# A change to a kernel

A Trainium2 kernel in raw Bass. Each change is traced through the code before it is run; then its result is given, and at the end why.

## The inputs

From the reference program:

~~~python
D_MODEL = 1024
BATCH = 1
SEQ = 128
DEPTH = 2
DEC_BATCH = 1
DEC_SEQ = 256
PAST_LEN = 128
GRID_W = 64
N_MIXERS = 2
N_MLSTM_LAYERS = (DEPTH + 1) // 2
N_ATTN_LAYERS = DEPTH // 2
EPS = 1e-6
M_HEADS = 4
M_DQK = D_MODEL // (2 * M_HEADS)
M_DV = D_MODEL // M_HEADS
M_CHUNK = 128
M_CONV_W = 3
M_QK_DIM = 2 * M_HEADS * M_DQK
M_V_DIM = M_HEADS * M_DV
M_IN_DIM = M_QK_DIM + M_V_DIM + M_V_DIM + 4 * M_HEADS
M_F_BIAS_LO = 3.0
M_F_BIAS_HI = 6.0
A_HEADS = 16
A_KV_HEADS = 4
A_HEAD_DIM = D_MODEL // A_HEADS
A_ROPE_AXIS = A_HEAD_DIM // 2
ROPE_THETA = 10000.0
Q_BLOCK = 128
A_QKV_DIM = (A_HEADS + 2 * A_KV_HEADS) * A_HEAD_DIM
P_HEADS = 8
P_NKEYS = 128
P_NEXPERTS = P_NKEYS * P_NKEYS
P_DKEY = 256
P_TOPK = 16
P_TOKEN_BLOCK = 128
kernel_name = 'hybrid_mlstm_gqa_peer_diffusion_step'
~~~

The reference program's inputs, by name, type and shape:

~~~text
x_prompt: float32 [1, 128, 1024]
x_sample: float32 [1, 256, 1024]
state_mlstm_C: float32 [1, 1, 2, 4, 128, 256]
state_mlstm_n: float32 [1, 1, 2, 4, 128]
state_mlstm_m: float32 [1, 1, 2, 4]
cache_attn_k: float32 [1, 1, 4, 128, 64]
cache_attn_v: float32 [1, 1, 4, 128, 64]
c: float32 [1, 1024]
c_ctx: float32 [1024]
ada_w: float32 [2, 1024, 6144]
ada_b: float32 [2, 6144]
norm_g: float32 [2, 2, 1024]
final_g: float32 [1024]
mlstm_w_in: float32 [1, 1024, 3088]
mlstm_conv_w: float32 [1, 3, 1024]
mlstm_conv_b: float32 [1, 1024]
mlstm_gate_b: float32 [1, 16]
mlstm_head_g: float32 [1, 1024]
mlstm_w_out: float32 [1, 1024, 1024]
attn_w_qkv: float32 [1, 1024, 1536]
attn_q_g: float32 [1, 64]
attn_k_g: float32 [1, 64]
attn_w_out: float32 [1, 1024, 1024]
peer_w_q: float32 [2, 1024, 2048]
peer_subkeys: float32 [2, 8, 2, 128, 128]
peer_u: float32 [2, 16384, 1024]
peer_v: float32 [2, 16384, 1024]
~~~

## The kernel

This version passes the check below. Parts that the changes do not touch are left out, as marked.

~~~python
import concourse.bass as bass
from concourse import mybir
from contextlib import ExitStack
import numpy as np
F32 = mybir.dt.float32
U32 = mybir.dt.uint32
ALU = mybir.AluOpType
ACT = mybir.ActivationFunctionType
AX = mybir.AxisListType
P = 128
D = 1024
KC = D // P
EPS = 1e-6
DEPTH = 2
MH, DQK, DV = 4, 128, 256
KSCALE = DQK ** -0.5
AH, AKV, HD = 16, 4, 64
ASCALE = HD ** -0.5
QKV = (AH + 2 * AKV) * HD
PH, NKEYS, TOPK = 8, 128, 16
NSETS = 2 * PH
EXPERTS = NKEYS * NKEYS
SLOTS = PH * TOPK
GS = 2
GROUPS = SLOTS // GS
QUARTERS = 4
QH = PH // QUARTERS
RING = 7
AHEAD = 8
WC = 256
HALF = KC // 2
WRING = 5
BANKS = 6
NEG = -1.0e30
PAIRS = [(0, 1, 16), (1, 3, 8), (4, 4, 3), (8, 8, 1)]
assert all(j < w for i0, n, w in PAIRS for i in range(i0, i0 + n) for j in range(TOPK) if (i + 1) * (j + 1) <= TOPK)
NPAIRS = sum(n * w for _, n, w in PAIRS)
PAIR_STARTS = np.cumsum([0] + [w for _, n, w in PAIRS for _ in range(n)])[:TOPK]
PACK = 64
SIDE_PLACES = [(0, 1, 3, 4, 5), (1, 3, 5), (1, 3, 5), (0, 1, 3, 4, 5), (1, 3, 5), (1, 3, 5)]
FIRST_STAGES = (18, 44, 58)
FIRST_SIDE = [(1, 3, 5), (0, 1, 3, 4, 5), tuple(range(RING)), (0, 1, 3, 4, 5)]
BLOCKS = {"P": [0], "S": [1, 2]}
COND = [0, 1, 1]
# ... lines 45 to 51 left out
NSMALL = _at
DEALS = {
# ... lines 54 to 57 left out
    def norm(l, w, g):
        for b in BLOCKS[g]:
            yield ("NORM", l, w, b)
            yield ("NT", l, w, b)
# ... lines 62 to 80 left out
    def attention(g):
        nb = len(BLOCKS[g])
        yield from norm(1, 0, g)
        yield from (("AQKV", g, 0), ("AQKV", g, 1), ("AN", g, 0), ("AQKV", g, 2), ("AN", g, 1), ("AN", g, 2))
        yield from (("AT", g, b) for b in range(nb))
        yield from ((k, g, b, kv) for b in range(nb) for kv in range(AKV) for k in ("AS", "AP", "AV"))
        yield ("T2", 1, g)
        yield from (("OUT", 1, g, h) for h in range(2))
    def choice(l, g, b, quarters, queries):
        quarters = list(quarters)
        if queries:
            yield ("PQ", l, g, quarters[0])
        for n, q in enumerate(quarters):
            yield ("PS", l, g, b, q)
            if queries and n + 1 < len(quarters):
                yield ("PQ", l, g, quarters[n + 1])
            yield from ((k, l, g, b, q) for k in ("PT", "PC", "PG"))
    def cost(s):
        both = "S" in s
        return {"MLQK": 13, "MLV": 13, "MLO": 7, "OUT": 13, "PQ": 13, "AQKV": 13, "AS": 4, "AP": 5, "AV": 5, "MR": 3, "MC": 1}.get(s[0], 0) / (2 - both) \
            or {"MLD": 4, "MLW": 4, "MLA": 4, "MLB": 4, "MLE": 5, "MLC": 3, "MLK": 2, "MLU": 5, "MLG": 5, "MLH": 4, "MLM": 3, "MLN": 3, "PS": 4, "PC": 5, "PG": 7, "PT": 5, "AN": 8, "CONV": 6, "NT": 4}.get(s[0], 6)
# ... lines 102 to 131 left out
    def cell(kinds, d):
        return [(k, "P", d, 0) for k in kinds]
    def mod(l, q):
        for j in range(4):
            yield ("MR", l, q, j)
            if j:
                yield ("MC", l, q, j - 1)
        yield ("MC", l, q, 3)
    def among(steps, extra):
        steps, extra = list(steps), list(extra)
        places = [n for n, s in enumerate(steps) if s[0] not in ("PQ", "OUT", "T2", "PS", "NORM")]
        done = 0
        for n, s in enumerate(steps):
            yield s
            upto = sum(m <= n for m in places) * len(extra) // len(places)
            yield from extra[done:upto]
            done = upto
# ... lines 149 to 166 left out
    quarter = {q: [(k, 0, "P", 0, q) for k in ("PT", "PC", "PG")] for q in others}
# ... lines 168 to 178 left out
PLAN = list(plan())
FIRST_SCORES = ("PS", 0, "P", 0, 0)
# ... lines 181 to 183 left out
    order, i = [], 0
    while i < len(PLAN):
        if PLAN[i][0] in late and PLAN[i + 1][0] == "GROUPS":
# ... lines 187 to 243 left out
    def cols(w, first, n, per):
        return [(w[first + j], per * (j + 1) - 1) for j in range(n)]
# ... lines 246 to 263 left out
EARLY = WRING + 2 * RING * GS
# ... lines 265 to 268 left out
        for src, last in weight_tiles(s, A):
# ... lines 270 to 277 left out
ACT_ENDS = ("INIT", "CONV")
IDLE = {"P": ("INIT", "MLK", "NORM", "CONV", "MLN", "MLM", "PT", "PC", "PG", "AN", "FIN", "YOUT", "CACHE"), "A": ("MC", "MLH", "MLC", "MLK", "MLM", "PT", "PC", "OUT", "FIN", "AP", "AV"),
        "D": ("INIT", "MLC", "MR", "MLQK", "MLO", "PQ", "AQKV", "T2", "CACHE", "GATE", "FG")}
def dve_ends(s):
    return s[0] in ("MLV", "MLH", "MLE", "MLM", "OUT", "PT", "PC", "PG", "AN", "FIN", "YOUT", "NORM") \
        or (s[0] == "MC" and s[2] in (1, 4) and s[3] == 3)
def needed(i, who):
    s = PLAN[i]
    def after(*kinds):
        return max(j for j in range(i) if PLAN[j][0] in kinds) + 1
# ... lines 288 to 338 left out
DIAGS = [(ring, j) for j in range(GS) for ring in range(RING) if j < GS - 1 or not all(ring in p for p in SIDE_PLACES)]
def has_side(order, ring, g):
    if order == 0:
        return ring in FIRST_SIDE[sum(g >= n for n in FIRST_STAGES)]
    return ring in SIDE_PLACES[order]
def side_sums(n):
    return sum(has_side(g // GROUPS, g % RING, g % GROUPS) for g in range(n))
def trunk(nc, A, O):
    ctx = ExitStack()
    with ctx:
        def sb(name, shape, dt=F32):
            return ctx.enter_context(nc.sbuf_tensor(name, shape, dt))
        def sem(name):
            return ctx.enter_context(nc.semaphore(name))
# ... lines 353 to 360 left out
        gate = sb("gate", [P, 3, SLOTS])
        act_in = sb("act_in", [P, RING, GS])
        act_out = sb("act_out", [P, RING, GS])
        wv = sb("wv", [P, RING, GS])
        cs = sb("cs", [P, KC, 32])
        side = sb("side", [P, D])
# ... lines 367 to 370 left out
        ARENA = 8220
        arena = sb("arena", [P, ARENA])
        def cst(name):
            a, n = SMALL[name]
            return small[:, a:a + n]
# ... lines 376 to 382 left out
        def area(at, *shape):
            n = 1
            for v in shape:
                n *= v
            assert at + n <= ARENA, (at, shape)
            a = arena[:, at:at + n]
            if len(shape) == 2:
                a = a.rearrange("p (a b) -> p a b", b=shape[1])
            if len(shape) == 3:
                a = a.rearrange("p (a b c) -> p a b c", b=shape[1], c=shape[2])
            return a, at + n
# ... lines 394 to 400 left out
        W = xn[:, 0:512].rearrange("p (h n) -> p h n", n=P)
        WT = xn[:, 512:1024].rearrange("p (h n) -> p h n", n=P)
# ... lines 403 to 406 left out
        def normed(s):
            return xb[:, 1, :] if s[1:3] == (0, 0) and s[3] > 0 else xn
# ... lines 409 to 413 left out
        def squares_of(part, nb):
            return (xn if part == 2 else area(D + 2 * QKV + part * D, D)[0])[:, 0:nb * (512 if part < 2 else 256)]
# ... lines 416 to 427 left out
        def cols(a, n):
            return st[:, a:a + n]
# ... lines 430 to 440 left out
        def cell(g, d):
            if (g, d) != ("P", 1):
                return (W, WT, Cst, rall, nMp, t12, ae, dww, dw)
            second = [side[:, 8 * i:8 * i + n] for i, n in enumerate((4, 4, 8, 8, 8, 8))]
            return (hm[:, 1, 0:512].rearrange("p (h n) -> p h n", n=P), hm[:, 1, 512:1024].rearrange("p (h n) -> p h n", n=P),
                    va[:, 1], *second)
        def carries(s):
            return ("MLC", *s[1:]) in PLAN
        def weighed_keys(g, d):
            return diag[:].rearrange("p a b -> p (a b)")[:, 512 * d:512 * d + 512].rearrange("p (h n) -> p h n", n=P) if g == "P" else W
        def opened(g, b, h):
            return va[:, 1, h, 0:DV] if b else xb[:, 1, h * DV:(h + 1) * DV]
        def shared(g, d):
            return 0 if g == "P" else d
# ... lines 455 to 458 left out
        acc = ctx.enter_context(nc.psum_tensor("acc", [P, D], F32))
        banks = [ctx.enter_context(nc.psum_tensor(f"bank{i}", [P, 512], F32)) for i in range(BANKS)]
# ... lines 461 to 467 left out
        act_step, dve_step = sem("act_step"), sem("dve_step")
# ... lines 469 to 478 left out
        dots, gelus, weighted, diags, summed = sem("dots"), sem("gelus"), sem("weighted"), sem("diags"), sem("summed")
        side_summed, side_zero = sem("side_summed"), sem("side_zero")
        sum_read, y_done, stored = sem("sum_read"), sem("y_done"), sem("stored")
        def places(who):
            owner, seen = [], {}
            place = {"first": 0, "chain": 0}
            before, held = [], 0
            total = {"A": 0, "D": 0, "acts": 0, "dves": 0}
            for s in PLAN:
                before.append((len(owner), total["A"], total["D"] - held, total["acts"], total["dves"]))
                shared = len(s) > 2 and s[1:3] == ("P", 0)
                held += {"MLD": 1, "MLW": len(psum_tiles(s)) - 1, "MLA": shared - 1, "MLC": len(psum_tiles(s)), "MLK": shared - 1}.get(s[0], 0)
                for e in psum_tiles(s):
                    total[e] += 1
                    owner.append((e, total[e]))
                total["acts"] += s[0] in ACT_ENDS
                total["dves"] += dve_ends(s)
            def begin(i):
                place["first"] = before[i][0]
                s = PLAN[i]
                if s[0] in (*IDLE[who], "GROUPS") or (s[0] == "PS" and who == "A" and s[4]) \
                        or (s[0] == "MLU" and who == "A") or s[0] == "STATE" or (s[0] == "NORM" and who == "A" and s[3] == 2) \
                        or (s[0] in ("MLD", "MLB", "MLE") and who == "A" and s[1] == "P"):
                    return 0, 0, 0, 0, 0
                counts = before[needed(i, who)]
                return (0, counts[1], 0, 0, 0) if s[0] == "PS" and who == "P" else counts
            def of(step):
                return before[PLAN.index(step)][0] - place["first"]
            def tile(j):
                return banks[(place["first"] + j) % BANKS]
            def full(j):
                return place["first"] + j + 1
            def by(j):
                return freed[owner[place["first"] + j][0]]
            def emptied(j):
                return owner[place["first"] + j][1]
            def next_of(sem, k=1):
                key = id(sem)
                seen[key] = seen.get(key, 0) + k
                return seen[key]
            def one():
                place["chain"] += 1
                return 1
            def noted():
                return place["chain"]
            return begin, of, tile, full, by, emptied, next_of, one, noted
        def weight_place(i):
            if i < WRING:
                return wt[:, i, :]
            row, half = divmod(i - WRING, 2)
            return rows[:, row, half * HALF * WC:(half + 1) * HALF * WC]
        def tok(b):
            return slice(b * P, (b + 1) * P)
        GORDER = [(0, 0), (0, 1), (0, 2), (1, 0), (1, 1), (1, 2)]
        def run_groups(eng, s, body, last_ones):
            _, l, b, lo, hi = s
            order = GORDER.index((l, b))
            base = order * GROUPS
            def straight(g0, g1):
                for g in range(g0, g1):
                    n = base + g
                    body(order, n, g * GS, n % RING, n // RING, g, False)
            g = min(max(lo + 1, 3), hi)
            body(order, base + lo, lo * GS, (base + lo) % RING, (base + lo) // RING, lo, True)
            straight(lo + 1, g)
            whole = (hi - g) // RING
            if whole >= 2:
                assert order > 0
                with eng.Fori(0, whole) as i:
                    for k in range(RING):
                        n = base + g + k
                        body(order, i * RING + n, i * (RING * GS) + (g + k) * GS, n % RING, i + n // RING, None, False)
                g += whole * RING
            straight(g, hi)
            if hi == GROUPS:
                last_ones(order, base + GROUPS)
        block = ctx.enter_context(nc.Block())
        @block.sync
        def _(sp):
            sp.dma_start(small[:], A["small"]).then_inc(inputs_in, 16)
            for n, (src, place, turn, free) in enumerate(loads):
                if n == 4:
                    sp.dma_start(x[:, 0, :], A["x_prompt"][0]).then_inc(prompt_in, 16)
                if n == EARLY:
                    sp.dma_start(x[:, 1:3, :], A["x_sample"][0].rearrange("(b p) n -> p b n", p=P)).then_inc(sample_in, 16)
                if free:
                    sp.wait_ge(tile_full, free)
                sp.dma_start(weight_place(place)[:, 0:src.shape[1]], src).then_inc(w_in[place], 16)
        @block.gpsimd
        def _(pool):
            for n, (l, b) in enumerate(GORDER):
                for g in range(n * GROUPS, (n + 1) * GROUPS):
                    if g % (GROUPS // QUARTERS) == 0:
                        pool.wait_ge(experts_chosen, g // (GROUPS // QUARTERS) + 1)
                    if g >= RING:
                        pool.wait_ge(summed, g - RING + 1)
                        if side_sums(g - RING + 1):
                            pool.wait_ge(side_summed, side_sums(g - RING + 1))
                    for j in range(GS):
                        r = (g % RING) * GS + j
                        slot = (g - n * GROUPS) * GS + j
                        if g < RING:
                            pool.wait_ge(tile_full, max(last_use[WRING + 2 * r], last_use[WRING + 2 * r + 1]))
                        nc.gpsimd.indirect_dma_start(
                            out=rows[:, r, :], out_offset=None, in_=A["uv"],
                            in_offset=bass.IndirectOffsetOnAxis(ap=eidx[:, b, slot:slot + 1], axis=0))\
                            .then_inc(rows_in[r], 16)
        @block.tensor
        def _(pe):
            begin, of, tile, full, by, emptied, next_of, one, noted = places("P")
            used = [0]
            def open_tile(j):
                if full(j) > BANKS:
                    pe.wait_ge(by(j - BANKS), emptied(j - BANKS))
                return tile(j)
            def mm(out, lhsT, rhs, start, stop):
                return nc.tensor.matmul(out, lhsT, rhs, start=start, stop=stop)
            def weights():
                halves = loads[used[0]:used[0] + 2]
                used[0] += 2
                seen = [0]
                parts = [weight_place(place).rearrange("p (k n) -> p k n", k=HALF) for _, place, _, _ in halves]
                def part(k, c=slice(0, WC)):
                    if k // HALF >= seen[0]:
                        _, place, turn, _ = halves[seen[0]]
                        seen[0] += 1
                        pe.wait_ge(w_in[place], 16 * turn)
                    return parts[k // HALF][:, k % HALF, c]
                return part
            def product(out, lhs, rhs):
                for k in range(KC):
                    last = mm(out, lhs(k), rhs(k), k == 0, k == KC - 1)
                return last
            def transposes(out, ins):
                for i, a in enumerate(ins):
                    last = nc.tensor.transpose(out[:, i * P:(i + 1) * P], a, ident)
                return last
            def by_token(n_tiles, blocks):
                for j in range(n_tiles):
                    w = weights()
                    for b in range(blocks):
                        t = open_tile(j * blocks + b)
                        product(t[:, 0:WC], lambda k: hT[:, k, tok(b)], lambda k: w(k)).then_inc(tile_full, 1)
            def by_feature(n_tokens):
                for j in range(2):
                    w = weights()
                    for i in range(2):
                        t = open_tile(2 * j + i)
                        product(t[:, 0:n_tokens], lambda k: w(k, slice(i * P, (i + 1) * P)),
                                lambda k: hT[:, k, 0:n_tokens]).then_inc(tile_full, 1)
            def on_all_partitions(j, column):
                for i in range(2):
                    t = open_tile(j + i)
                    for k in range(4):
                        last = mm(t[:, k * P:(k + 1) * P], column(4 * i + k).to_broadcast([P, P]), ident, True, True)
                    last.then_inc(tile_full, 1)
            def add_up(order, n, ring, g):
                first = g == 0
                pe.wait_ge(diags, n + 1)
                for j in range(GS - has_side(order, ring, g)):
                    r = ring * GS + j
                    for h in range(2):
                        last = nc.tensor.matmul(acc[:, h * 512:(h + 1) * 512], diag[:, DIAGS.index((ring, j)), :],
                                                rows[:, r, D + h * 512:D + (h + 1) * 512],
                                                start=first and j == 0, stop=True, skip_group_check=True)
                last.then_inc(summed, 1)
            def group(order, n, slot, ring, turn, g, opens):
                if g == 2 and n >= GROUPS:
                    pe.wait_ge(sum_read, n // GROUPS)
                if g is None or g >= 2:
                    add_up(order, n - 2, (ring - 2) % RING, None if g is None else g - 2)
            def last_groups(order, n):
                add_up(order, n - 2, (n - 2) % RING, GROUPS - 2)
                add_up(order, n - 1, (n - 1) % RING, GROUPS - 1)
            pe.wait_ge(inputs_in, 16)
            for n_entry in in_order("P"):
# ... lines 655 to 663 left out
                if dves:
                    pe.wait_ge(dve_step, dves)
                if k == "GROUPS":
                    run_groups(pe, s, group, last_groups)
# ... lines 668 to 675 left out
                elif k == "MC":
                    sums = of(("MR", *s[1:]))
                    t = open_tile(0)
                    pe.wait_ge(by(sums), emptied(sums))
                    for i in range(2):
                        last = mm(t[:, 2 * i:2 * i + 2], mod_rows[:, s[3] % 2, i * P:(i + 1) * P], cst("pick"), True, True)
# ... lines 682 to 721 left out
                elif k == "MLA":
# ... lines 723 to 725 left out
                    else:
                        scores = of(("MLW", g, shared(g, d), b))
                        pe.wait_ge(by(scores), emptied(scores))
                    transposes(open_tile(0), [cell(g, d)[0][:, h, :] for h in range(MH)]).then_inc(tile_full, 1)
                elif k in ("MLB", "MLE"):
# ... lines 731 to 745 left out
                elif k == "MLU":
# ... lines 747 to 749 left out
                    else:
                        keys = of(("MLC", g, shared(g, d), b))
                        pe.wait_ge(by(keys), emptied(keys))
                    for h in range(MH):
                        t = open_tile(h)
# ... lines 755 to 767 left out
                elif k == "PS":
                    _, l, g, b, part = s
                    _, place, turn, _ = loads[used[0]]
                    used[0] += 1
                    pe.wait_ge(w_in[place], 16 * turn)
                    w = weight_place(place)
                    t = open_tile(0)
# ... lines 775 to 803 left out
                        transposes(open_tile(i), [prA[i][:, c * P:(c + 1) * P] for c in range(nk)]).then_inc(tile_full, 1)
                elif k == "AV":
                    _, g, b, kv = s
                    nk = 1 if g == "P" else 3
                    out = open_tile(0)
                    for i in range(4):
                        for c in range(nk):
                            v = vc[:, kv, :] if nk == 3 and c == 0 else \
                                qkv[:, c - (nk == 3), (AH + AKV + kv) * HD:(AH + AKV + kv + 1) * HD]
                            last = mm(out[:, i * HD:(i + 1) * HD], prA[i][:, c * P:(c + 1) * P], v, c == 0, c == nk - 1)
                    last.then_inc(tile_full, 1)
                elif k == "GATE":
                    c = COND[s[2]]
                    on_all_partitions(0, lambda q: modT[:, s[1], 40 + q, c:c + 1])
                elif k == "FG":
                    on_all_partitions(0, lambda q: cst("final_g")[:, q:q + 1])
        @block.scalar
        def _(act):
            begin, of, tile, full, by, emptied, next_of, one, noted = places("A")
            sent = {"stored": 0, "state_out": 0}
            def f(out, in_, func, **kw):
                return nc.scalar.activation(out, in_, func, **kw)
            def copy_tile(j, out, n=512, view=None):
                act.wait_ge(tile_full, full(j))
                t = tile(j)[:, 0:n]
                f(out, view(t) if view else t, ACT.Copy).then_inc(act_freed, 1)
            def rsqrt_parts(srcs, out=xn):
                n = len(srcs)
                for b, src in enumerate(srcs):
                    if b:
                        act.wait_ge(act_chain, noted())
                    last = f(out, src, ACT.Square, accum_out=ssq[:, b:b + 1])
                    if b < n - 1:
                        last.then_inc(act_chain, one())
                last.then_inc(squares, 1)
                act.wait_ge(mean_sq, next_of(mean_sq))
                f(sd[:, 0:n], ms[:, 0:n], ACT.Sqrt).then_inc(root, 1)
            def diagonals(order, n, ring, g):
                act.wait_ge(weighted, n + 1)
                for j in range(GS - has_side(order, ring, g)):
                    last = f(diag[:, DIAGS.index((ring, j)), :], ident, ACT.Copy, scale=wv[:, ring, j:j + 1])
                last.then_inc(diags, 1)
            def group(order, n, slot, ring, turn, g, opens):
                if opens and g != 0:
                    diagonals(order, n - 1, (ring - 1) % RING, None if g is None else g - 1)
                act.wait_ge(dots, n + 1)
                f(act_out[:, ring, :], act_in[:, ring, :], ACT.Gelu).then_inc(gelus, 1)
                if not opens:
                    diagonals(order, n - 1, (ring - 1) % RING, None if g is None else g - 1)
            def last_groups(order, n):
                diagonals(order, n - 1, (n - 1) % RING, GROUPS - 1)
            def store(out, in_):
                act.dma_start(out, in_).then_inc(stored, 16)
                sent["stored"] += 1
            act.wait_ge(inputs_in, 16)
            for n_entry in in_order("A"):
                s = PLAN[n_entry]
                k = s[0]
                tiles, by_act, by_dve, acts, dves = begin(n_entry)
                if tiles:
                    act.wait_ge(tile_full, tiles)
                if by_act:
                    act.wait_ge(act_freed, by_act)
                if by_dve:
                    act.wait_ge(dve_freed, by_dve)
                if acts:
                    act.wait_ge(act_step, acts)
                if dves:
                    act.wait_ge(dve_step, dves)
                if k == "GROUPS":
                    run_groups(act, s, group, last_groups)
                    continue
                if noted():
                    act.wait_ge(act_chain, noted())
                if k == "INIT":
                    act.wait_ge(zeroed, 1)
                    f(cs[:, :, 0:2], cst("cond").rearrange("p (k c) -> p k c", c=2), ACT.Silu).then_inc(act_step, 1)
                elif k == "MR":
                    copy_tile(0, mod_rows[:, s[3] % 2, :], WC)
                elif k == "NORM":
                    if s == ("NORM", 0, 0, 0):
                        act.wait_ge(prompt_in, 16)
                    if s == ("NORM", 0, 0, 1):
                        act.wait_ge(sample_in, 16)
                    if s[3] < 2:
                        rsqrt_parts([x[:, b, :] for b in ((1, 2) if s[3] else (0,))], normed(s))
                elif k == "NT":
                    _, l, w, b = s
                    c = COND[b]
                    act.wait_ge(tile_full, full(0))
                    t = tile(0)
                    place = tok(b - (b > 0))
# ... lines 896 to 918 left out
                elif k == "MLG":
                    n = 8 * len(BLOCKS[s[1]])
                    act.wait_ge(abs_gate, next_of(abs_gate))
                    f(gtmp[:, 2, 0:n], gtmp[:, 1, 0:n], ACT.Exp, scale=-1.0).then_inc(act_chain, one())
                    act.wait_ge(act_chain, noted())
                    f(gtmp[:, 3, 0:n], gtmp[:, 2, 0:n], ACT.Ln, bias=1.0).then_inc(soft_gate, 1)
# ... lines 925 to 943 left out
                elif k in ("MLB", "MLE"):
                    if s[1] == "S":
                        act.wait_ge(act_chain, noted())
                        for i in range(2):
                            h = i + 2 * (k == "MLE")
                            act.wait_ge(tile_full, full(2 * i))
                            t = tile(2 * i)
                            f(Nn[:, h, :], t[:, 0:DV + 1], ACT.Copy, scale=ae[:, h:h + 1]).then_inc(act_freed, 1)
                elif k == "STATE":
                    for d in range(2):
                        last = of(("MLU", "P", d, 0)) + MH - 1
                        act.wait_ge(by(last), emptied(last))
                        act.dma_start(O["new_C"][0, 0, d].rearrange("h p v -> p h v"), cell("P", d)[2][:, :, 0:DV]).then_inc(state_out, 16)
                        act.dma_start(O["new_n"][0, 0, d].rearrange("h p -> p h"), cell("P", d)[2][:, :, DV], allow_slow_non_contiguous=True).then_inc(state_out, 16)
# ... lines 958 to 966 left out
                elif k == "MLO":
                    _, g, h = s
                    for b in range(len(BLOCKS[g])):
                        act.wait_ge(tile_full, full(b))
                        gates = opened(g, b, h)
                        f(gates, tile(b)[:, 0:WC], ACT.Tanh, scale=0.5).then_inc(act_chain, one())
                        act.wait_ge(act_chain, noted())
                        f(gates, gates, ACT.Copy, scale=0.5, bias=0.5).then_inc(act_freed, 1)
                elif k == "T2":
                    _, l, g = s
                    nb = len(BLOCKS[g])
                    for b in range(nb):
                        for i in range(2):
                            act.wait_ge(tile_full, full(2 * b + i))
                            t = tile(2 * b + i)
                            if l == 0:
# ... lines 983 to 1005 left out
                elif k == "AQKV":
                    _, g, third = s
                    nb = len(BLOCKS[g])
                    for j in range(2):
                        for b in range(nb):
                            c = (2 * third + j) * WC
                            if third < 2 or j == 0:
                                act.wait_ge(tile_full, full(j * nb + b))
                                n = 512 if third < 2 else 256
                                f(squares_of(third, nb)[:, b * n + j * WC:b * n + (j + 1) * WC], tile(j * nb + b)[:, 0:WC], ACT.Square)
# ... lines 1016 to 1034 left out
                    copy_tile(2, kTa[:, :, tok(b + (g == "S"))], 512, lambda t: t.rearrange("p (v n) -> p v n", n=P))
                elif k == "AS":
                    _, g, b, kv = s
                    n = P if g == "P" else 3 * P
                    for i in range(4):
                        act.wait_ge(row_max, next_of(row_max))
                        act.wait_ge(tile_full, full(i))
                        t = tile(i)
                        f(prA[i][:, 0:n], t[:, 0:n], ACT.Exp, bias=nsmx[:, i:i + 1], scale=ASCALE,
                                   accum_out=rsum[:, i:i + 1]).then_inc(act_freed, 1)
                elif k == "GATE":
                    for i in range(2):
                        copy_tile(i, gbc[:, i * 512:(i + 1) * 512])
                elif k == "FG":
                    for i in range(2):
                        copy_tile(i, final_gain[:, i * 512:(i + 1) * 512])
                elif k == "YOUT":
                    b = s[1]
                    rsqrt_parts([x[:, b, :]])
                    act.wait_ge(y_done, next_of(y_done))
                    store(O["y_prompt"][0] if b == 0 else O["y_sample"][0, tok(b - 1), :], x[:, b, :])
            act.wait_ge(stored, 16 * sent["stored"])
            act.wait_ge(state_out, 16 * sent["state_out"])
        @block.vector
        def _(dve):
            begin, of, tile, full, by, emptied, next_of, one, noted = places("D")
            V = nc.vector
            def bc(ap, n):
                return ap.unsqueeze(len(ap.shape)).to_broadcast([*ap.shape, n])
            def rsqrt(n, width):
                V.tensor_scalar(ms[:, 0:n], ssq[:, 0:n], 1.0 / width, EPS, ALU.mult, ALU.add).then_inc(mean_sq, 1)
                dve.wait_ge(root, next_of(root))
                V.reciprocal(rstd[:, 0:n], sd[:, 0:n]).then_inc(dve_chain, one())
                dve.wait_ge(dve_chain, noted())
            def top16(vals, idx, srcs, meanwhile):
                sets = range(len(srcs))
                for e in sets:
                    V.max(vals[:, e, 0:8], srcs[e]).then_inc(dve_chain, one())
                meanwhile()
                dve.wait_ge(dve_chain, noted())
                for e in sets:
                    V.max_index(idx[:, e, 0:8], vals[:, e, 0:8], srcs[e]).then_inc(dve_chain, one())
                dve.wait_ge(dve_chain, noted())
                for e in sets:
                    V.match_replace(srcs[e], vals[:, e, 0:8], srcs[e], NEG).then_inc(dve_chain, one())
                dve.wait_ge(dve_chain, noted())
                for e in sets:
                    V.max(vals[:, e, 8:16], srcs[e]).then_inc(dve_chain, one())
                dve.wait_ge(dve_chain, noted())
                for e in sets:
                    last = V.max_index(idx[:, e, 8:16], vals[:, e, 8:16], srcs[e])
                    if e < len(srcs) - 1:
                        last.then_inc(dve_chain, one())
                last.then_inc(dve_step, 1)
            def weigh(b, n, slot, ring):
                dve.wait_ge(gelus, n + 1)
                g = gate[:, b, slot:slot + GS] if isinstance(slot, int) else gate[:, b, bass.ds(slot, GS)]
                V.tensor_tensor(wv[:, ring, :], act_out[:, ring, :], g, ALU.mult).then_inc(weighted, 1)
            def add_up(n, ring):
                dve.wait_ge(weighted, n + 1)
                V.scalar_tensor_tensor(side[:], rows[:, ring * GS + GS - 1, D:2 * D], wv[:, ring, GS - 1:GS], side[:],
                                       ALU.mult, ALU.add).then_inc(side_summed, 1)
            left = []
            def finish():
                for b, order, n, slot, ring in left:
                    weigh(b, n, slot, ring)
                    if has_side(order, ring, n % GROUPS):
                        add_up(n, ring)
                left.clear()
            def group(b, place):
                def body(order, n, slot, ring, turn, g, opens):
                    if opens:
                        finish()
                    if g == 0:
                        V.memset(side[:], 0.0).then_inc(side_zero, 1)
                        dve.wait_ge(side_zero, n // GROUPS + 1)
                    for j in range(GS):
                        r = ring * GS + j
                        dve.wait_ge(rows_in[r], turn * 16 + 16)
                        last = V.tensor_tensor_reduce(out=rows[:, r, 0:D], in0=rows[:, r, 0:D], in1=xb[:, place, :],
                                                      scale=1.0, scalar=0.0, op0=ALU.mult, op1=ALU.add,
                                                      accum_out=act_in[:, ring, j:j + 1])
                    last.then_inc(dots, 1)
                    if not opens:
                        weigh(b, n - 1, slot - GS, (ring - 1) % RING)
                        if has_side(order, (ring - 1) % RING, None if g is None else g - 1):
                            add_up(n - 1, (ring - 1) % RING)
                return body
            V.memset(cs[:], 0.0).then_inc(zeroed, 1)
            dve.wait_ge(inputs_in, 16)
            for n_entry in in_order("D"):
                s = PLAN[n_entry]
                k = s[0]
                tiles, by_act, by_dve, acts, dves = begin(n_entry)
                if tiles:
                    dve.wait_ge(tile_full, tiles)
                if by_act:
                    dve.wait_ge(act_freed, by_act)
                if by_dve:
                    dve.wait_ge(dve_freed, by_dve)
                if acts:
                    dve.wait_ge(act_step, acts)
                if dves:
                    dve.wait_ge(dve_step, dves)
                if k == "GROUPS":
                    if s[3] == 0:
                        dve.wait_ge(experts_chosen, QUARTERS * GORDER.index((s[1], s[2])) + 1)
                    run_groups(dve, s, group(s[2], GORDER.index((s[1], s[2])) % 2), lambda order, n: None)
                    _, l, b, lo, hi = s
                    order = GORDER.index((l, b))
                    n = order * GROUPS + hi - 1
                    left.append((b, order, n, (hi - 1) * GS, n % RING))
                    if hi == GROUPS:
                        finish()
                    continue
                if noted():
                    dve.wait_ge(dve_chain, noted())
                if k == "MC":
                    _, l, q, j = s
                    dve.wait_ge(tile_full, full(0))
                    t = tile(0)
                    n = slice(8 * q + 2 * j, 8 * q + 2 * j + 2)
                    V.tensor_tensor(modT[:, l, n, :], t[:, 0:4].rearrange("p (n c) -> p n c", c=2),
                                    bc(ada_b[:, l, n], 2), ALU.add).then_inc(dve_freed, 1)
                    if q in (1, 4) and j == 3:
                        dve.wait_ge(by(0), emptied(0))
                        w = q // 4
                        V.tensor_scalar(gain[:, l, w], modT[:, l, 8 * q:8 * q + 8, :], 1.0, None, ALU.add).then_inc(dve_chain, one())
                        dve.wait_ge(dve_chain, noted())
                        V.tensor_tensor(gain[:, l, w], gain[:, l, w], bc(norm_g[:, l, w], 2), ALU.mult).then_inc(dve_step, 1)
                elif k == "NORM":
                    if s[3] < 2:
                        dve.wait_ge(squares, next_of(squares))
                        rsqrt(1 + s[3], D)
                    at = s[3] == 2
                    V.tensor_scalar(normed(s), x[:, s[3], :], rstd[:, at:at + 1], None, ALU.mult).then_inc(dve_step, 1)
                elif k == "NT":
                    _, l, w, b = s
                    c = COND[b]
                    dve.wait_ge(tile_full, full(1))
                    t = tile(1)
                    place = tok(b - (b > 0))
# ... lines 1177 to 1180 left out
                elif k == "CONV":
# ... lines 1182 to 1186 left out
                    for i in range(4):
                        e = 4 * half + i
                        V.tensor_scalar(cv[:, e, 0:n], raw[:, e, 0:n], conv_w[:, e, 0:1], None, ALU.mult).then_inc(dve_chain, one())
                        dve.wait_ge(dve_chain, noted())
                        for j in (1, 2):
# ... lines 1192 to 1197 left out
                elif k == "MLV":
                    _, g, half = s
                    V.memset(va[:, 0:len(BLOCKS[g]), 2 * half:2 * half + 2, DV], 1.0).then_inc(dve_step, 1)
                elif k == "MLG":
                    g = s[1]
                    nb = len(BLOCKS[g])
                    n = 8 * nb
                    dve.wait_ge(tile_full, full(0))
                    t = tile(0)
                    gt = gates_all[:, 0:nb, :]
                    V.tensor_tensor(gt, t[:, 0:16 * nb].rearrange("p (b n) -> p b n", n=16),
                                          cst("gate_b").unsqueeze(1).to_broadcast([P, nb, 16]), ALU.add).then_inc(dve_freed, 1)
                    dve.wait_ge(by(0), emptied(0))
                    kinds = gtmp[:, 0, 0:16 * nb].rearrange("p (e k h) -> p e k h", k=2, h=MH)
                    fg, inp = kinds[:, :, 1, :], kinds[:, :, 0, :]
# ... lines 1213 to 1224 left out
                elif k == "MLH":
                    nb = len(BLOCKS[s[1]])
                    dve.wait_ge(tile_full, full(0))
                    t = tile(0)
                    V.tensor_copy(bt[:, 0:nb, :], t[:, 0:16 * nb].rearrange("p (b n) -> p b n", n=16)).then_inc(dve_freed, 1)
                    dve.wait_ge(by(0), emptied(0))
                    V.tensor_tensor(rcol[:, 0:nb].rearrange("p b d h -> p b (d h)"), ig[:, 0:nb].rearrange("p b d h -> p b (d h)"),
                                        bt[:, 0:nb, 0:8], ALU.add).then_inc(dve_step, 1)
                elif k == "MLD":
                    _, g, d, b = s
                    each = lambda m: m.unsqueeze(1).to_broadcast([P, MH, P])
                    W_, WT_ = cell(g, d)[0:2]
# ... lines 1237 to 1240 left out
                elif k == "MLW":
# ... lines 1242 to 1244 left out
                    sums = of(("MLD", *s[1:]))
                    dve.wait_ge(tile_full, full(sums))
                    t = tile(sums).rearrange("p (h n) -> p h n", n=P)
                    V.tensor_reduce(rall_, t, AX.X, ALU.max).then_inc(dve_chain, one())
                    V.tensor_tensor(W_, t, each(mask[:, d, :]), ALU.add).then_inc(dve_freed, 1)
                    dve.wait_ge(by(sums), emptied(sums))
                    V.tensor_reduce(rmx, W_, AX.X, ALU.max).then_inc(dve_chain, one())
                    dve.wait_ge(dve_chain, noted())
                    V.tensor_tensor(rmx, rmx, mst[:, d, :], ALU.max).then_inc(dve_chain, one())
                    dve.wait_ge(dve_chain, noted())
                    V.tensor_tensor(t12_[:, 0:4], mst[:, d, :], rmx, ALU.subtract).then_inc(dve_chain, one())
                    V.tensor_scalar(nMp_, rmx, -1.0, None, ALU.mult).then_inc(dve_chain, one())
                    dve.wait_ge(dve_chain, noted())
                    V.tensor_tensor(t12_[:, 4:8], bt[:, b, 4 * d:4 * d + 4], nMp_, ALU.add).then_inc(maxima, 1)
# ... lines 1259 to 1268 left out
                elif k == "MLA":
                    _, g, d, b = s
                    scores = of(("MLW", g, shared(g, d), b))
                    dve.wait_ge(tile_full, full(scores))
                    t = tile(scores)
                    dve.wait_ge(probs_raw, next_of(probs_raw))
# ... lines 1275 to 1277 left out
                elif k in ("MLB", "MLE"):
                    _, g, d, b = s
                    for i in range(2):
                        h = i + 2 * (k == "MLE")
                        if g == "S":
                            dve.wait_ge(by(2 * i), emptied(2 * i))
                            dve.wait_ge(tile_full, full(2 * i + 1))
                            t = tile(2 * i + 1)
                            V.tensor_tensor(Nn[:, h, :], t[:, 0:DV + 1], Nn[:, h, :], ALU.add).then_inc(dve_freed, 1)
                        else:
                            dve.wait_ge(tile_full, full(i))
                            t = tile(i)
                            V.tensor_copy(Nn[:, h, :], t[:, 0:DV + 1]).then_inc(dve_freed, 1)
                    if k == "MLB":
                        continue
                    dve.wait_ge(by(3 if g == "S" else 1), emptied(3 if g == "S" else 1))
                    V.tensor_scalar(den, Nn[:, :, DV], -1.0, None, ALU.mult).then_inc(dve_chain, one())
                    dve.wait_ge(dve_chain, noted())
                    V.tensor_tensor(den, den, Nn[:, :, DV], ALU.max).then_inc(dve_chain, one())
# ... lines 1297 to 1302 left out
                    if d == 0:
                        V.tensor_tensor(out, Nn[:, :, 0:DV], bc(rden, DV), ALU.mult).then_inc(dve_step, 1)
                    else:
                        for h in range(MH):
                            last = V.scalar_tensor_tensor(out[:, h, :], Nn[:, h, 0:DV], rden[:, h:h + 1], out[:, h, :], ALU.mult, ALU.add)
                            last.then_inc(dve_chain, one()) if h < MH - 1 else last.then_inc(dve_step, 1)
                elif k == "MLK":
                    _, g, d, b = s
                    dw_ = cell(g, d)[8]
                    dve.wait_ge(carry_exp, next_of(carry_exp))
                    V.tensor_scalar(dw_[:, 4:8], dw_[:, 4:8], KSCALE, None, ALU.mult).then_inc(dve_chain, one())
                    dve.wait_ge(dve_chain, noted())
                    keys = of(("MLC", g, shared(g, d), b))
                    dve.wait_ge(tile_full, full(keys))
                    V.tensor_tensor(weighed_keys(g, d), tile(keys)[:].rearrange("p (h n) -> p h n", n=P), bc(dw_[:, 4:8], P), ALU.mult)\
                        .then_inc(keys_weighed if (g, d) == ("P", 0) else dve_freed, 1)
                elif k == "MLU":
                    _, g, d, b = s
                    for h in range(MH):
                        dve.wait_ge(tile_full, full(h))
                        t = tile(h)
                        if g == "P":
# ... lines 1325 to 1336 left out
                elif k == "MLM":
                    _, g, b = s
                    for h in range(MH):
                        h1 = hm[:, b, h * DV:(h + 1) * DV]
                        last = V.scalar_tensor_tensor(h1, h1, rstd[:, MH * b + h:MH * b + h + 1], opened(g, b, h), ALU.mult, ALU.mult)
                        last.then_inc(dve_chain, one()) if h < MH - 1 else last.then_inc(dve_step, 1)
                elif k == "OUT":
                    _, l, g, half = s
# ... lines 1345 to 1347 left out
                    for j in range(2):
                        for b in range(nb):
                            i = j * nb + b
                            c = slice((2 * half + j) * WC, (2 * half + j + 1) * WC)
                            dve.wait_ge(tile_full, full(i))
                            t = tile(i)
                            tmp = xn[:, i * WC:(i + 1) * WC]
                            V.tensor_tensor(tmp, t[:, 0:WC], gbc[:, c], ALU.mult).then_inc(dve_freed, 1)
                            dve.wait_ge(by(i), emptied(i))
                            xc = x[:, BLOCKS[g][b], c]
                            last = V.tensor_tensor(xc, xc, tmp, ALU.add)
                            if i < 2 * nb - 1:
                                last.then_inc(dve_chain, one())
                    last.then_inc(dve_step, 1)
                elif k == "PS":
                    n = slice(2 * QH * s[4], 2 * QH * (s[4] + 1))
                    if s == FIRST_SCORES:
                        dve.wait_ge(state_out, 96)
                    dve.wait_ge(tile_full, full(0))
                    V.tensor_copy(sc[:, n, :], tile(0)[:].rearrange("p (e n) -> p e n", n=NKEYS)).then_inc(dve_freed, 1)
                elif k == "PT":
                    q = s[4]
# ... lines 1370 to 1383 left out
                elif k == "PG":
# ... lines 1385 to 1389 left out
                    tc = topc[:, heads, :]
                    V.tensor_scalar(gsum[:, 0:nh], tc[:, :, 0], -1.0, None, ALU.mult).then_inc(tops, 1)
                    dve.wait_ge(tops, next_of(tops))
                    pos = posu.rearrange("p h k -> p (h k)")[:, n]
# ... lines 1394 to 1416 left out
                    dve.wait_ge(dve_chain, noted())
                    V.tensor_scalar(piju[:, 1, n], piju[:, 0, n], PACK - 1, None, ALU.bitwise_and).then_inc(dve_chain, one())
                    dve.wait_ge(dve_chain, noted())
                    V.tensor_tensor(pij[:, 1, n], pos, piju[:, 1, n], ALU.subtract).then_inc(dve_chain, one())
# ... lines 1421 to 1434 left out
                    V.tensor_tensor(gate[:, blk, n].rearrange("p (h k) -> p h k", k=TOPK), tc, bc(grec[:, 0:nh], TOPK), ALU.mult)\
                        .then_inc(dve_step, 1)
                elif k == "AN":
                    _, g, part = s
# ... lines 1439 to 1524 left out
_OUTS = [("y_prompt", (1, 128, 1024)), ("y_sample", (1, 256, 1024)), ("new_C", (1, 1, 2, 4, 128, 256)),
# ... lines 1526 to 1529 left out
    def by_feature(a):
        return np.ascontiguousarray(a).reshape(-1, P).T
    def everywhere(a):
        return np.broadcast_to(np.ascontiguousarray(a).reshape(1, -1), (P, a.size))
# ... lines 1534 to 1555 left out
def tiles_of(w):
    layers, _, n = w.shape
    w = w.reshape(layers, KC, P, n // WC, WC).transpose(0, 3, 2, 1, 4)
    return np.ascontiguousarray(w).reshape(layers * (n // WC), P, KC * WC)
def kernel(**inputs):
# ... lines 1561 to 1565 left out
    arrays["cache_k"] = np.ascontiguousarray(np.tile(v["cache_attn_k"][0, 0].transpose(2, 0, 1).reshape(HD, AKV * P), (2, 1)))
# ... lines 1567 to 1576 left out
    A = {n: nc.dram_tensor(f"in_{n}", a.shape, mybir.dt.from_np(a.dtype), kind="ExternalInput").ap() for n, a in arrays.items()}
    O = {n: nc.dram_tensor(f"out_{n}", shape, F32, kind="ExternalOutput").ap() for n, shape in _OUTS}
# ... lines 1579 to 1582 left out
~~~

## The check

Each version is built for the chip and then run in the instruction-level simulator with its race detector on. The run must end, and the outputs must be finite and agree with the reference within bounds. A version can fail by a data race, a semaphore race, a deadlock, NaN or inf, wrong values, a read of memory that it has not written, or a refusal by the build. The simulator fills memory that was never written with NaN and refuses most reads of bytes that still belong to an earlier tile.

## Change 1, to the kernel above

~~~diff
--- before.py
+++ after.py
@@ -521,7 +521,11 @@
                 return 1
             def noted():
                 return place["chain"]
-            return begin, of, tile, full, by, emptied, next_of, one, noted
+            def gated(order, quarter):
+                l, b = GORDER[order]
+                g = "S" if b else "P"
+                return before[PLAN.index(("PG", l, g, BLOCKS[g].index(b), quarter)) + 1][4]
+            return begin, of, tile, full, by, emptied, next_of, one, noted, gated
         def weight_place(i):
             if i < WRING:
                 return wt[:, i, :]
@@ -585,7 +589,7 @@
                             .then_inc(rows_in[r], 16)
         @block.tensor
         def _(pe):
-            begin, of, tile, full, by, emptied, next_of, one, noted = places("P")
+            begin, of, tile, full, by, emptied, next_of, one, noted, gated = places("P")
             used = [0]
             def open_tile(j):
                 if full(j) > BANKS:
@@ -819,7 +823,7 @@
                     on_all_partitions(0, lambda q: cst("final_g")[:, q:q + 1])
         @block.scalar
         def _(act):
-            begin, of, tile, full, by, emptied, next_of, one, noted = places("A")
+            begin, of, tile, full, by, emptied, next_of, one, noted, gated = places("A")
             sent = {"stored": 0, "state_out": 0}
             def f(out, in_, func, **kw):
                 return nc.scalar.activation(out, in_, func, **kw)
@@ -838,20 +842,21 @@
                 last.then_inc(squares, 1)
                 act.wait_ge(mean_sq, next_of(mean_sq))
                 f(sd[:, 0:n], ms[:, 0:n], ACT.Sqrt).then_inc(root, 1)
-            def diagonals(order, n, ring, g):
+            def group(order, n, slot, ring, turn, g, opens):
+                b = GORDER[order][1]
+                if g is not None and (opens or g % (GROUPS // QUARTERS) == 0):
+                    act.wait_ge(dve_step, gated(order, g // (GROUPS // QUARTERS)))
+                act.wait_ge(dots, n + 1)
+                f(act_out[:, ring, :], act_in[:, ring, :], ACT.Gelu).then_inc(gelus, 1)
+                act.wait_ge(gelus, n + 1)
+                for j in range(GS):
+                    share = gate[:, b, slot + j:slot + j + 1] if isinstance(slot, int) else gate[:, b, bass.ds(slot + j, 1)]
+                    last = f(wv[:, ring, j:j + 1], act_out[:, ring, j:j + 1], ACT.Copy, scale=share)
+                last.then_inc(weighted, 1)
                 act.wait_ge(weighted, n + 1)
                 for j in range(GS - has_side(order, ring, g)):
                     last = f(diag[:, DIAGS.index((ring, j)), :], ident, ACT.Copy, scale=wv[:, ring, j:j + 1])
                 last.then_inc(diags, 1)
-            def group(order, n, slot, ring, turn, g, opens):
-                if opens and g != 0:
-                    diagonals(order, n - 1, (ring - 1) % RING, None if g is None else g - 1)
-                act.wait_ge(dots, n + 1)
-                f(act_out[:, ring, :], act_in[:, ring, :], ACT.Gelu).then_inc(gelus, 1)
-                if not opens:
-                    diagonals(order, n - 1, (ring - 1) % RING, None if g is None else g - 1)
-            def last_groups(order, n):
-                diagonals(order, n - 1, (n - 1) % RING, GROUPS - 1)
             def store(out, in_):
                 act.dma_start(out, in_).then_inc(stored, 16)
                 sent["stored"] += 1
@@ -871,7 +876,7 @@
                 if dves:
                     act.wait_ge(dve_step, dves)
                 if k == "GROUPS":
-                    run_groups(act, s, group, last_groups)
+                    run_groups(act, s, group, lambda order, n: None)
                     continue
                 if noted():
                     act.wait_ge(act_chain, noted())
@@ -1057,7 +1062,7 @@
             act.wait_ge(state_out, 16 * sent["state_out"])
         @block.vector
         def _(dve):
-            begin, of, tile, full, by, emptied, next_of, one, noted = places("D")
+            begin, of, tile, full, by, emptied, next_of, one, noted, gated = places("D")
             V = nc.vector
             def bc(ap, n):
                 return ap.unsqueeze(len(ap.shape)).to_broadcast([*ap.shape, n])
@@ -1086,22 +1091,17 @@
                     if e < len(srcs) - 1:
                         last.then_inc(dve_chain, one())
                 last.then_inc(dve_step, 1)
-            def weigh(b, n, slot, ring):
-                dve.wait_ge(gelus, n + 1)
-                g = gate[:, b, slot:slot + GS] if isinstance(slot, int) else gate[:, b, bass.ds(slot, GS)]
-                V.tensor_tensor(wv[:, ring, :], act_out[:, ring, :], g, ALU.mult).then_inc(weighted, 1)
             def add_up(n, ring):
                 dve.wait_ge(weighted, n + 1)
                 V.scalar_tensor_tensor(side[:], rows[:, ring * GS + GS - 1, D:2 * D], wv[:, ring, GS - 1:GS], side[:],
                                        ALU.mult, ALU.add).then_inc(side_summed, 1)
             left = []
             def finish():
-                for b, order, n, slot, ring in left:
-                    weigh(b, n, slot, ring)
+                for order, n, ring in left:
                     if has_side(order, ring, n % GROUPS):
                         add_up(n, ring)
                 left.clear()
-            def group(b, place):
+            def group(place):
                 def body(order, n, slot, ring, turn, g, opens):
                     if opens:
                         finish()
@@ -1116,7 +1116,6 @@
                                                       accum_out=act_in[:, ring, j:j + 1])
                     last.then_inc(dots, 1)
                     if not opens:
-                        weigh(b, n - 1, slot - GS, (ring - 1) % RING)
                         if has_side(order, (ring - 1) % RING, None if g is None else g - 1):
                             add_up(n - 1, (ring - 1) % RING)
                 return body
@@ -1139,11 +1138,11 @@
                 if k == "GROUPS":
                     if s[3] == 0:
                         dve.wait_ge(experts_chosen, QUARTERS * GORDER.index((s[1], s[2])) + 1)
-                    run_groups(dve, s, group(s[2], GORDER.index((s[1], s[2])) % 2), lambda order, n: None)
+                    run_groups(dve, s, group(GORDER.index((s[1], s[2])) % 2), lambda order, n: None)
                     _, l, b, lo, hi = s
                     order = GORDER.index((l, b))
                     n = order * GROUPS + hi - 1
-                    left.append((b, order, n, (hi - 1) * GS, n % RING))
+                    left.append((order, n, n % RING))
                     if hi == GROUPS:
                         finish()
                     continue
~~~

### Trace

1. Hunks in order.
 - `places` gains `gated(order, quarter)`, a `dve_step` count, and returns it. The unpackings on PE, ACT and DVE get a tenth name.
 - ACT `diagonals` and `last_groups` go. ACT `group` now waits `dve_step`, `dots`, runs Gelu, waits `gelus`, writes `wv` with `scale=share` from `gate`, increments and waits `weighted`, writes `diag` for the same group and increments `diags`.
 - DVE `weigh` goes, with its `gelus` wait and its `weighted` increment. `finish`, `group` and `left` lose `b` and `slot`.

2. Counts. There are 64 groups per order, RING 7 and GS 2. `weighted` had one increment per group from DVE and now has one per group from ACT. For n=0 the values are dots 1, gelus 1, weighted 1, diags 1. Each group, opening or last, makes all its increments inside its own body, so no group is left for a tail and `lambda order, n: None` loses nothing. PE `add_up` for n waits `diags` n+1, which is met. `weighted` has a single incrementing engine, as before.

3. Does ACT read its own fresh results safely? Gelu writes `act_out` and increments `gelus`; `act.wait_ge(gelus, n + 1)` stands before the two Copies. These write `wv[:, ring, 0]` and `wv[:, ring, 1]`, and only the second increments `weighted`. ACT is strict FIFO by the Trainium skill's TensorE page, and the increment is attached to the later engine instruction. `act.wait_ge(weighted, n + 1)` precedes the use of `wv` as a scale, which is where the VectorE page warns of stale scalars. Closed by that wait.

4. Who has written `gate` before ACT reads it? PG on DVE ends with the write to `gate[:, blk, n]` and `.then_inc(dve_step, 1)`. `before[index + 1][4]` is the `dves` total including that PG. `dve_ends` lists PG, so the count includes it. A quarter is 16 groups or 32 slots, equal to QH*TOPK = 32, so `g // 16` names the right quarter. Group 0 waits quarter 0, and group 16 waits quarter 1.

5. Inside `Fori`, `g` is None and a crossing of group 16, 32 or 48 has no `dve_step` wait. Is the gate unordered there? ACT still waits `dots` n+1. That increment sits on a DVE dot product issued after the PG, because the pool cannot fetch those rows before `experts_chosen` for the quarter. The lines in PG that increment it are left out. The old DVE `weigh` read `gate` in this same place with only `gelus`, itself reached through `dots`, in front of it. DVE is strict FIFO, so the dots increment follows the gate write. No unordered read follows.

6. Can the new `dve_step` wait block for ever? It asks for a count reached at a PG. DVE must have issued that PG before its own group of that quarter, or the rows would never arrive. `in_order` is partly left out; its printed part concerns steps next to a GROUPS step, and GROUPS itself adds nothing to `dve_step`. The wait asks for nothing beyond what `dots` already needs. No cycle appears.

7. Is the PG key in PLAN? `choice` and `quarter` build `(k, l, g, b, q)`, with P block 0. For S, `blk` in PG is a different name from the tuple's block, which fits `BLOCKS[g].index(b)`. The S calls are left out, so nothing more is claimed.

8. Overwrite of `wv`, n=7, ring 0. Earlier readers are ACT's diagonals of group 0 and DVE `add_up(0)`. ACT waits dots 8. DVE's dots of group 7 waited `rows_in`, whose DMA followed `summed` 1 and `side_summed` covering group 0. Summed 1 follows diags 1. Both readers are done. For group 70 the same chain holds with summed 64.

9. Overwrite of `act_in` by DVE. Before, `weigh` waited `gelus`, and that wait is gone. At n=7 DVE first waits `rows_in`, then summed 1, diags 1, weighted 1, gelus 1 follow backwards. Gelu(0) has read `act_in[:, 0]`. Closed by `pool.wait_ge(summed, g - RING + 1)`.

10. `diag` is now written one group sooner. For n=7 the entries of ring 0 were read by PE `add_up(0)`; dots 8 implies summed 1, so that read has completed. Group 0 now writes `diag` at once, where `weighed_keys` of P lay. Its dots need expert rows, chosen from layer 0 queries, which come after MLU output, so the old PE reads are over.

11. Can layer 1's PG overwrite `gate[:, 0]` while ACT still reads order 0? Layer 1 scores for the block need x after the order's accumulated sum, hence `summed` 64, diags 64 and every Copy with a gate scale. For blocks 1 and 2 the same data chain gives 128 and 192. The removed same-engine order is replaced.

12. DVE tail. A group kept in `left` may be added up after intermediate steps. `add_up` waits `weighted` n+1, which ACT now gives without any further DVE work. At n=63 ACT needs dots 64, already incremented when `finish()` runs. No mutual wait. `side` zeroing still follows the previous `finish()`, and `n % GROUPS` for the tail is unchanged.

13. Operand legality. `share` is [P, 1] fp32 in SBUF, allowed as a scale by the ScalarE page. In straight code its offset is a constant. In the loop it is `bass.ds(slot + j, 1)`, a register-held offset in a pointer scale; the old one was a tensor input. The Trainium skill does not say whether a scale pointer may be held in a register. The last address, slot 127, stays inside SLOTS. No space grows.

14. Values: Copy with a scale gives act_out*gate in fp32, the same product as `ALU.mult`. `has_side(order, ring, g)` now takes the current group's own ring and g; order 0 never enters the loop because of `assert order > 0`, so g is an integer there.

15. Forecast: no printed line shows an open order. The riskiest access is ACT's gate read across a quarter inside the loop, closed by `act.wait_ge(dots, n + 1)`. The remaining doubt is the dynamic scale operand, which could make the build refuse. A pass is expected.

Verdict before the run: it passes the check (chance of passing: 77 in 100).

### Result

The version failed with a data race.

~~~text
RaceCondition: Single-core race (core 0)
READ(side) without proper synchronization with prior op WRITE(side) which is DVE instruction #535, but this READ is only synchronized with DVE instructions through #534.
Prior Instruction I-15822 : DVE TensorScalarPtr wait:S[weighted]>=22 out=[dt.float32@side_set:[[1024, 128], [1, 1024]]] in=[dt.float32@rows_set+3072:[[28672, 128], [1, 1024]], dt.float32@wv_set+1:[[14, 128], [1, 1]], dt.float32@side_set:[[1024, 128], [1, 1024]]] op0=AluOpType.mult reverse0=False op1=AluOpType.add reverse1=False apply_transpose=False is_tensor_scalar_addr=False is_scalar_tensor_tensor=True is_tensor_tensor_scan=False negate_second_output=False  update:S[side_summed]++1
Current Instruction I-15828 : DVE TensorScalarPtr wait:S[weighted]>=23 out=[dt.float32@side_set:[[1024, 128], [1, 1024]]] in=[dt.float32@rows_set+7168:[[28672, 128], [1, 1024]], dt.float32@wv_set+3:[[14, 128], [1, 1]], dt.float32@side_set:[[1024, 128], [1, 1024]]] op0=AluOpType.mult reverse0=False op1=AluOpType.add reverse1=False apply_transpose=False is_tensor_scalar_addr=False is_scalar_tensor_tensor=True is_tensor_tensor_scan=False negate_second_output=False  update:S[side_summed]++1
~~~

## Trying a fix

The message names two DVE updates of `side`. The prior one, #535, waits `weighted` 22 and is `add_up(21)`; the current one waits 23 and is `add_up(22)`, ordered only through #534. In `body`, `add_up(n - 1)` follows the dots of group n. The order is dots of 22, `add_up(21)`, dots of 23, `add_up(22)`. `weighted` 23 now comes from ACT after `dots` 23, and group 22's increment precedes #535. The removed DVE `weigh` made its increment after the previous `add_up`, so moving it set off the race. A repair must order each update after the last. Inside `Fori` n is held in a register, so `side_sums(n)` cannot be computed there; waiting for `dots` of the current group, issued after the previous update, serves. `finish` has no newer dot product, but its n is an integer, so it needs `side_summed`.

~~~diff
--- before.py
+++ after.py
@@ -1100,4 +1100,6 @@
                 for order, n, ring in left:
                     if has_side(order, ring, n % GROUPS):
+                        if side_sums(n):
+                            dve.wait_ge(side_summed, side_sums(n))
                         add_up(n, ring)
                 left.clear()
@@ -1118,4 +1120,5 @@
                     if not opens:
                         if has_side(order, (ring - 1) % RING, None if g is None else g - 1):
+                            dve.wait_ge(dots, n + 1)
                             add_up(n - 1, (ring - 1) % RING)
                 return body
~~~

For the named pair, `add_up(22)` now waits `dots` 24, whose increment follows `add_up(21)` on DVE. The tail waits for all earlier side sums, including `add_up(62)` before `add_up(63)`. Both waits ask only for increments DVE has already issued, so they add no cycle and take no space. The build got past the register-held scale. What remains is a left-out reader of `side` or `gate` that relied on the old DVE increment. Chance of passing: 85 in 100.

The patched version passed the check.

The run confirms that both waits together satisfy the checker; nothing was run on a chip. The patch cures the order and keeps the change, but `add_up` in `body` now always waits for the current dots, also where the group before has no side sum and `weighted` alone already gave the order. The forecast's "including `add_up(62)` before `add_up(63)`" is false: wherever local group 63 has a side sum, 62 has none. The `finish` wait was not tested alone.

## Why change 1 failed

On DVE the checker takes an earlier update on the same engine as complete only when a wait or an explicit drain proves it. `add_up` has only its `weighted` wait. In the passing kernel `weigh`, on DVE behind the earlier side sum, supplied that proof.

The VectorE page agrees that DRAIN does not secure a same-engine read-after-write, but measured that one intervening DVE op removes the stale read. Two dots intervene in the body, so by that measurement the chip would not read stale data there, and the wait in `body` mainly supplies the proof that the checker asks for.

The trace in hindsight. Step 2 stopped short: "`weighted` has a single incrementing engine, as before" is true as a count, but the step did not ask what the DVE increment had ordered on DVE. Step 12 visited `add_up`, but tested only for a mutual wait and the place of the zeroing; the order of two successive side sums was never examined. Step 15's "no printed line shows an open order" is therefore false. Step 8 also names a reader that does not exist: ring 0 is not in `FIRST_SIDE[0]`, so group 0 has no DVE `add_up(0)`, and `side_sums(1)` is 0, so the pool makes no `side_summed` wait for group 7. Its conclusion for ACT's read still holds through `summed` 1.

`FIRST_SIDE[1]` = (0, 1, 3, 4, 5) gives neighbouring groups side sums; running bodies 22 and 23 shows the gap.

Step 3 applied the stale-operand warning to ACT's `wv` and never to DVE's `side`. Step 13's doubt about the register-held scale did not stop the build: the message comes from the simulator, and the patched version keeps that operand. Why groups 17 to 19 were not reported first cannot be told from the printed lines; it may depend on segment bounds in the left-out plan.

To carry over. When an increment moves to another engine, list the waits on it by the engine that used to make it, and check whether they also proved that engine's own earlier accesses complete. The new chain may reach back only to an instruction before it.
